# A change to a kernel

A Trainium2 kernel in raw Bass. Each change is traced through the code before it is run; then its result is given, and at the end why.

## The inputs

From the reference program:

~~~python
D_MODEL = 1024
BATCH = 1
SEQ = 256
DEPTH = 2
GRID_W = 64
CTX_LEN = 256
N_BRANCH = 3
BRANCH_W = 1024
Q_BLOCK = 128
EPS = 1e-6
ROPE_BASE = 10000.0
NEG_INF = -1e30
MLA_HEADS = 8
MLA_NOPE = 64
MLA_ROPE = 32
MLA_V = 128
MLA_Q_RANK = 384
MLA_KV_RANK = 256
DIFF_HEADS = 8
DIFF_HD = 64
DIFF_V = 2 * DIFF_HD
SWA_HEADS = 16
SWA_KV_HEADS = 4
SWA_GROUP = SWA_HEADS // SWA_KV_HEADS
SWA_HD = 64
WINDOW = 128
IN_SPLITS = (MLA_Q_RANK, MLA_KV_RANK, MLA_ROPE,
             DIFF_HEADS * 2 * DIFF_HD, DIFF_HEADS * 2 * DIFF_HD, DIFF_HEADS * DIFF_V,
             SWA_HEADS * SWA_HD, SWA_KV_HEADS * SWA_HD, SWA_KV_HEADS * SWA_HD,
             N_BRANCH * BRANCH_W, N_BRANCH * D_MODEL)
D_IN = sum(IN_SPLITS)
DEPTH_2 = 4
N_MIXERS = 3
CHUNK = 128
A_WIDTH = 2 * D_MODEL
A_GROUPS = 8
A_GROUP_DIM = A_WIDTH // A_GROUPS
HEAD_DIM = 128
B_HEADS = D_MODEL // HEAD_DIM
B_PATTERNS = ((128, 1), (512, 4), (2048, 16))
N_B_GROUPS = len(B_PATTERNS)
B_WIDTH = B_HEADS * HEAD_DIM
def setup_inputs(seed=0):
    out = dict(first_inputs(seed))
    for name, value in second_inputs(seed + 1).items():
        if name != "x":
            out[name + "_2"] = value
    return out
def setup_inputs(seed=0):
    import zlib
    import numpy as np
    out = dict(_drawn_inputs(seed))
    spreads = {}
    factors = {'b_mod': 3.304,
     'norm_g': 3.666,
     'mla_q_norm': 8.0,
     'mla_kv_norm': 8.0,
     'diff_subln': 6.383,
     'swa_sink': 8.0,
     'b_q_gain_2': 5.345,
     'b_k_gain_2': 6.35}
    for name, (base, spread) in spreads.items():
        noise = np.random.default_rng([zlib.crc32(name.encode()), seed]).standard_normal(out[name].shape)
        drawn = base * np.exp(spread * noise) if base else spread * noise
        out[name] = __import__('jax').numpy.asarray(drawn.astype(out[name].dtype))
    for name, factor in factors.items():
        out[name] = (out[name] * factor).astype(out[name].dtype)
    return out
~~~

## The kernel

This version passes the check below. Parts that the changes do not touch are left out, as marked.

~~~python
import math
from contextlib import ExitStack
import concourse.bass as bass
import numpy as np
from concourse import mybir
F32 = mybir.dt.float32
F32R = mybir.dt.float32r
ALU = mybir.AluOpType
ACT = mybir.ActivationFunctionType
AX_X = mybir.AxisListType.X
P = 128
D = 1024
KD = D // P
CTX_TILES = (0, 1)
LAT_TILES = (2, 3)
ALL_TILES = CTX_TILES + LAT_TILES
EPS = 1e-6
NEG = -1e30
QR, KVR, ROT, NOPE, MV, MH = 384, 256, 32, 64, 128, 8
MQ = NOPE + ROT
DH, DHD = 8, 64
SH, SG, SD = 16, 4, 64
OFF_QC, OFF_KV, OFF_DQ, OFF_DK, OFF_DV = 0, 384, 672, 1696, 2720
OFF_SQ, OFF_SKV, OFF_Z, OFF_GM = 3744, 4768, 5280, 8352
SKV = SG * SD
BH = 8
NBG = 3
POOLS = (2, 4, 8, 16)
# ... lines 29 to 34 stand in the diff
PT_SLOTS = 3
FIRST = 2
B_LAG = 3
CARRIERS = (("gm", 0, 0, 0), ("gm", 0, 0, 1), ("t", 0, 0, 0), ("t", 0, 0, 1),
            ("dq", 0, 0), ("dq", 0, 1), ("dk", 0, 0), ("dk", 0, 1),
            ("z", 0, 1, 1), ("gm", 0, 1, 0), ("gm", 0, 1, 1), ("t", 0, 1, 0), ("t", 0, 1, 1),
            ("sk", 0), ("sq", 0, 0), ("sq", 0, 1))
SUMMED = ((0, 4), (0, 5), (1, 0), (1, 1), (1, 2), (1, 3), (1, 4), (1, 5))
VEC = {}
_at = 0
for _name, _rows in (("b_mod", 48), ("norm_g", 16), ("q_norm", 6), ("kv_norm", 4), ("subln", 2),
                     ("gain2", 32), ("final_norm", 8)):
    VEC[_name] = _at
    _at += _rows
NVEC = _at
VEC2 = {"b_s": 0, "c_scale": 16, "b_q": 32, "b_k": 35}
NVEC2 = 38
def summed_sides(l, j):
    return (1,) if l and j > 3 else (0, 1)
class Signals:
    def __init__(self, nc, ctx, known):
        self.nc, self.ctx, self.known = nc, ctx, known
        self.sems, self.count, self.seen = {}, {}, {}
    def sem(self, name):
        if name not in self.sems:
            self.sems[name] = self.ctx.enter_context(self.nc.semaphore(name))
        return self.sems[name]
    def up(self, name, key=None):
        self.count[name] = self.count.get(name, 0) + 1
        self.seen[name, key] = (name, self.count[name])
        return self.sem(name), 1
    def same(self, name, key, other):
        self.seen[name, key] = (other, self.count[other])
    def emptying(self, name, key, job):
        self.seen[name, key] = ("emptied", job)
    def at(self, name, key=None):
        if not self.known:
            return self.sem(name), 1
        other, value = self.known[name, key]
        if other == "emptied":
            return self.emptied(value)
        return self.sem(other), value
    def nth(self, name, n):
        return self.sem(name), n
    def use_bank(self, key, bank, n):
        self.seen["bank", key] = (bank, n)
    def bank(self, key):
        return self.known["bank", key] if self.known else (0, 1)
    def filled(self, key):
        b, n = self.bank(key)
        return self.sem(f"bank{b}_filled"), n
    def emptied(self, key):
        b, n = self.bank(key)
        return self.sem(f"bank{b}_emptied"), n
    def empties(self, key):
        return self.sem(f"bank{self.bank(key)[0]}_emptied"), 1
class Unit:
    def __init__(self, kind, key, tiles, left, src, rows, col, width, **more):
        self.kind, self.key, self.tiles, self.left, self.width = kind, key, tiles, left, width
        kt = rows // P
        self.chunks = [(src, k, min(KT, kt - k), col, width) for k in range(0, kt, KT)]
        self.kt = kt
        self.more = more
        self.at = []
        self.riders = []
        self.pfirst = self.plast = None
def plan():
    steps, chunks, to_split = [], [], []
    def modulation_unit(l, j):
        return Unit("mod", ("mod", l, j), (0,), ("cond",), ("w_mod", l), D, 512 * j, 512)
    def gemm(*args, **more):
        return place(Unit(*args, **more))
    riding = [(sums, m) for sums in (modulation_unit(*lj) for lj in SUMMED) for m in range(D // (P * KT))]
    def place(u):
        u.pfirst = len(to_split)
        for n, chunk in enumerate(u.chunks):
            u.at.append(len(chunks))
            if u.kind != "mod":
                to_split.append(len(chunks))
            chunks.append(chunk)
# ... lines 115 to 224 left out
    for i in range(4):
# ... lines 226 to 231 left out
        if kind == 0:
# ... lines 233 to 246 left out
            for q in range(2):
                if q and i < 3:
                    steps.append(("turn_h2", i + 1, 0))
                gemm("add", ("x2", i, q), LAT_TILES, ("wide", i), ("a_w_out_2", j), 2048, 512 * q, 512, j=q)
# ... lines 251 to 275 left out
        else:
# ... lines 277 to 286 left out
            for q in range(2):
# ... lines 288 to 290 left out
                gemm("add", ("x2", i, q), LAT_TILES, ("wide", i), ("c_w_out_2", j), 2048, 512 * q, 512, j=q)
# ... lines 292 to 294 left out
C_PART = {"q": ("qc", slice(0, QR), 0), "kv": ("kvc", slice(QR, QR + KVR), 4)}
# ... lines 296 to 308 left out
def program(nc, dram, out, known):
    ctx = ExitStack()
    with ctx:
        S = Signals(nc, ctx, known)
# ... lines 313 to 385 left out
        IDENT = place("ident", [P, P])
# ... lines 387 to 418 left out
        banks = [ctx.enter_context(nc.psum_tensor(f"bank{b}", [P, 512], F32)) for b in range(8)]
        POOL = {"wide": (0, 1, 2, 3), "turn": (4, 5), "out": (6, 7), "turn4": (4, 5, 6, 7)}
# ... lines 421 to 430 left out
        def ps(key):
            return banks[S.bank(key)[0]]
# ... lines 433 to 451 left out
        summed = {sums.at[m] for u in units for _, sums, m in u.riders}
# ... lines 453 to 470 left out
        def left_high_low(left, k, t):
# ... lines 472 to 478 left out
            if left[0] == "wide":
# ... lines 480 to 490 left out
        def left_ready(left, k):
# ... lines 492 to 507 left out
            if left[0] == "wide":
                return S.emptied(("turn", "wide", left[1], k // 2))
# ... lines 510 to 540 left out
        def _(sp):
            def rows(name, src, at, count, which):
                sp.dma_start(ROWS[at:at + count, which, :], src).then_inc(S.sem("cond_landed"), 16)
            def weights(c):
# ... lines 545 to 548 left out
                _, _, kt, _, width = chunks[c]
                raw, (landed, _) = landing(c)
# ... lines 551 to 553 left out
            sp.dma_start(IDENT[:, :], dram["k_ident"]).then_inc(S.sem("ident_landed"), 16)
# ... lines 555 to 565 left out
        def _(pool):
# ... lines 567 to 656 left out
        def _(pe):
            turns = {p: 0 for p in POOL}
# ... lines 659 to 663 left out
            def take(pool, key):
                b = POOL[pool][turns[pool] % len(POOL[pool])]
# ... lines 666 to 681 left out
            def gemm(u, turned):
                open_banks = {}
                if u.kind == "mod":
                    j = u.key[2]
                    for n in range(len(u.chunks)):
                        if (j, n) == (2, 1):
                            select(0, 0, "wide")
                        if (j, n) == (3, 2):
                            select(0, 1, "wide")
                        for k in {(2, 2): (0,), (2, 3): (1,), (1, 3): (2,), (3, 0): (3,)}.get((j, n), ()):
                            turn(*h_piece(0, k, "turn"))
                        ride(u, n, "out" if j % 2 else "wide")
                    if j == 3:
                        for k in (4, 5):
                            turn(*h_piece(0, k, "turn"))
                    return
                for n, (src, k0, kt, col, width) in enumerate(u.chunks):
                    while late and late[0][0] <= n:
                        turn(*late.pop(0)[1])
                    if u.more.get("head") and n == 1:
                        l, r, qt = u.more["head"]
                        attend(l, r, qt, 0, FIRST)
                    if turned and turns_inside(u) and n == len(u.chunks) - 1:
                        turn_qk(turned)
                    if u.more.get("tail") and n in (1, 2):
                        l, r, qt = u.more["tail"]
                        done = len(items(l, r, qt))
                        if n == 1:
                            attend(l, r, qt, done, done + LAG)
                        else:
                            attend(l, r, qt, done + LAG, done + PV_LAG)
                    c = u.at[n]
                    pe.wait_ge(*S.at("w_low", c))
                    slot = part_of[c] % PART_SLOTS
                    for t in u.tiles:
                        if n == 0:
                            open_banks[t] = take("wide", (u.key, t))
                        b = open_banks[t]
                        for kk in range(kt):
                            k = k0 + kk
                            once(left_ready(u.left, k))
                            high, low = left_high_low(u.left, k, t)
                            o = banks[b][:, 0:width]
                            wh, wl = WH[:, slot, kk, 0:width], WL[:, slot, kk, 0:width]
                            pe.matmul(o, high, wh, start=(k == 0), stop=False)
                            pe.matmul(o, high, wl, start=False, stop=False)
                            mm = pe.matmul(o, low, wh, start=False, stop=(k == u.kt - 1))
                        if n == len(u.chunks) - 1:
                            mm.then_inc(*fills(b))
                            if t == u.tiles[-1]:
                                S.same("w_used", c, f"bank{b}_filled")
                        elif t == u.tiles[-1]:
                            mm.then_inc(*S.up("w_used", c))
                if turned and not turns_inside(u):
                    turn_qk(turned)
            def ride(u, n, pool="out"):
                c = u.at[n]
                k0 = u.chunks[n][1]
                raw, landed = landing(c)
                pe.wait_ge(*landed)
                once(left_ready(u.left, k0))
                once(S.at("banks_cleared"))
                if n == 0:
                    rider_bank[0] = take(pool, (u.key, 0))
                b = rider_bank[0]
                last = n == len(u.chunks) - 1
                for kk in range(KT):
                    for half in range(2):
                        a = 32 * (2 * kk + half)
                        mm = pe.matmul(banks[b][a:a + 2, 0:256], COND[:, k0 + kk, :],
                                       raw[:, kk, 256 * half:256 * half + 256], start=(n == 0), stop=last)
                if last:
                    mm.then_inc(*fills(b))
                    S.same("w_used", c, f"bank{b}_filled")
                else:
                    mm.then_inc(*S.up("w_used", c))
            def turn(key, parts, pool="turn", after=()):
                for event in after:
                    once(S.at(*event))
                b = take(pool, key)
                for src, col in parts:
                    p, m = src.shape
                    mm = pe.transpose(banks[b][0:m, col:col + p], src, IDENT[0:p, 0:p])
                mm.then_inc(*fills(b))
            def vectors():
                pe.wait_ge(S.sem("rows_landed"), 16 * 11)
                turn(("vec", 0), [(ROWS[0:NVEC, 0, :], 0)])
                turn(("vec", 1), [(ROWS[0:NVEC2, 1, :], 0)])
            def condition():
# ... lines 771 to 776 stand in the diff
                if l or j > 3:
                    sum_up(l, j)
                elif j > 1:
                    select(l, j, "wide")
                    if j == 3:
                        for k in (6, 7):
                            turn(*h_piece(0, k, "out"))
            def sum_up(l, j):
                pe.wait_ge(*S.at("mod_summed", (l, j)))
                once(S.at("ones"))
                b = take("turn", ("turn", "mod", l, j))
                for f in range(4):
                    for s in summed_sides(l, j):
                        mm = pe.matmul(banks[b][:, 2 * f + s:2 * f + s + 1], mod_sums(l, j)[:, s, P * f:P * f + P],
                                       ONES[:, 0:1], start=True, stop=True)
                mm.then_inc(*fills(b))
            def select(l, j, pool):
                once(S.emptied((("mod", l, j), 0)))
                once(S.at("selection"))
                b = take(pool, ("turn", "mod", l, j))
                for f in range(4):
                    mm = pe.matmul(banks[b][:, 2 * f:2 * f + 2], MODROW[0:98, P * (f % 2):P * (f % 2) + P],
                                   SEL[0:98, f // 2, :], start=True, stop=True)
                mm.then_inc(*fills(b))
            def norm(l, tiles):
                pass
            def h_piece(l, k, pool="turn4"):
                return (("turn", "h", l, k), [(XN[:, t, P * k:P * k + P], P * t) for t in ALL_TILES], pool,
                        [("normed_ctx" if t in CTX_TILES else "normed", (l, t, k // 4)) for t in ALL_TILES])
            def turn_h(l, half):
                turn_late(half, [h_piece(l, k) for k in range(4 * half, 4 * half + 4)])
            def split_h(which):
                pass
            def turn_h2(i, half):
                turn_late(1 if half else 2, [(("turn", "h2", i, k // 2),
                               [(X[:, t, P * kk:P * kk + P], 256 * (kk - k) + P * (t - 2))
                                for kk in (k, k + 1) for t in LAT_TILES], "turn4",
                               [("x_updated", (1 + i, t, half))
                                for t in LAT_TILES]) for k in (4 * half, 4 * half + 2)])
            def mla_norm(l, part, tiles):
                pass
            def turn_c(l, part, tiles):
                turn_late(3 if part == "kv" else 0,
                          [(("turn", "c", l, k), [(MC[:, t, P * k:P * k + P], P * t) for t in tiles], "turn4",
                            [("c_normed", (l, part))]) for k in C_PIECES[part]])
            def turn_qk(u):
                width, pieces = qk_parts(u)
                for t in u.tiles:
                    once(S.at("staged", (u.key, t)))
                    st = stage(stage_no[u.key, t])
                    turn(("turn", u.key, t), [(st[:, width * n:width * n + width], P * n) for n in range(pieces)],
                         "turn4")
            def qk_ready(l, r, t, h):
                q, k = {0: (("uq", l, h // 4), ("ukv", l, h // 2)), 1: (("dq", l, h // 4), ("dk", l, h // 4)),
                        2: (("sq", l, h // 8), ("sk", l))}[r]
                once(S.emptied(("turn", q, t)))
                for kt in key_tiles(t):
                    once(S.emptied(("turn", k, kt)))
            def values_ready(l, r, t, h):
                for kt in key_tiles(t):
                    once(S.emptied(({0: ("ukv", l, h // 2), 1: ("dv", l, h // 4), 2: ("sv", l)}[r], kt)))
            def attend_first(l, r, qt):
                pass
            def attend(l, r, qt, start=FIRST, stop=None):
                todo = items(l, r, qt)
                width = VALUE[r]
                for i in range(start, stop or len(todo)):
                    if i < len(todo):
                        t, h = todo[i]
                        nk = P * len(key_tiles(t))
                        qk_ready(l, r, t, h)
                        if r == 0:
                            b = take("turn4" if i < FIRST else "wide", ("s", l, r, t, h, 0))
                            pe.matmul(banks[b][:, 0:nk], QT[0:MQ, h, P * t:P * t + P], KTT[0:MQ, h, 0:nk],
                                      start=True, stop=True).then_inc(*fills(b))
                        elif r == 1 or h % 2 == 0:
                            halves = [(h, 0), (h, 1)] if r == 1 else [(h, 0), (h + 1, 0)]
                            two = [take("turn4" if i < FIRST else "wide", ("s", l, r, t, hh, m)) for hh, m in halves]
                            hq, hk = (h, h) if r == 1 else (h // 2, h // 4)
                            q_high, k_high = QH[:, hq, P * t:P * t + P], KH[:, hk, 0:nk]
                            ql = q_low(l, r, hq, 1, t).rearrange("p a c -> p (a c)")
                            kl = k_low(l, r, hk, 1, slice(0, nk)).rearrange("p a c -> p (a c)")
                            for m, b in enumerate(two):
                                a = slice(64 * m, 64 * m + 64)
                                pe.matmul(banks[b][:, 0:nk], q_high[a], k_high[a], start=True, stop=False)
                            for m, b in enumerate(two):
                                a = slice(64 * m, 64 * m + 64)
                                pe.matmul(banks[b][:, 0:nk], ql[a], k_high[a], start=False, stop=False)
                            for m, b in enumerate(two):
                                a = slice(64 * m, 64 * m + 64)
                                pe.matmul(banks[b][:, 0:nk], q_high[a], kl[a], start=False,
# ... lines 868 to 873 left out
                    if i >= PV_LAG:
# ... lines 875 to 886 left out
                        for n, kt in enumerate(kts):
                            mm = pe.matmul(banks[open_bank][:, width * gn:width * gn + width],
# ... lines 889 to 908 left out
            def gates(l, kinds):
                for s in kinds:
                    for j in range(2):
# ... lines 912 to 915 left out
                        pe.matmul(banks[b][:, :], ONES[:, :], stage(n), start=True, stop=True).then_inc(*fills(b))
# ... lines 917 to 928 left out
            def a_mix(i, j):
# ... lines 930 to 933 left out
                for t in LAT_TILES:
                    for g in range(0, 8, 2):
                        b = take("turn4", ("mix", i, t, g))
                        for q in range(2):
                            mm = pe.matmul(banks[b][:, 256 * q:256 * q + 256], WST[:, g + q, :],
                                           VV[:, t - 2, 256 * (g + q):256 * (g + q) + 256], start=True, stop=True)
                        mm.then_inc(*fills(b))
            def turn_wide(i, q):
                src = U if i in (0, 3) else YC
                pieces = [(("turn", "wide", i, k // 2),
# ... lines 944 to 952 left out
            def b_scores(i, t, h):
                nk = P * (t - 1)
                pool = "turn4" if i < FIRST else "wide"
                b = take(pool, ("bs", t, h, 0))
                for g in range(NBG):
# ... lines 958 to 960 left out
                    o = banks[b][:, nk * g:nk * g + nk] if not (g == 2 and t == 3) else banks[b][:, 0:nk]
# ... lines 962 to 971 left out
            def b_attend():
# ... lines 973 to 978 left out
                for i in range(FIRST, len(todo) + B_LAG + 1):
# ... lines 980 to 989 left out
                    if i > B_LAG:
# ... lines 991 to 999 left out
                        for q in range(3 * n):
                            mm = pe.matmul(banks[open_bank][:, P * (h % 4):P * (h % 4) + P], pt[:, P * q:P * q + P],
# ... lines 1002 to 1015 left out
            def c_pool(q):
# ... lines 1017 to 1019 left out
                for h in range(2):
                    b = take("turn4", ("turn", "pool", 2 * q + h))
                    for n in range(2):
                        c = 512 * q + P * (2 * h + n)
                        o = banks[b][:, 256 * n:256 * n + 256]
# ... lines 1025 to 1042 left out
        def _(act):
# ... lines 1044 to 1048 left out
            def load_table(func):
                n = tables[0]
                tables[0] += 1
                nc.scalar.activation(UNUSED[:, n:n + 1], IDENT[:, 0:1], func)
# ... lines 1053 to 1055 left out
            def prepare(upto):
                while prepared[0] < min(upto, len(to_split)):
                    n = prepared[0]
                    c = to_split[n]
                    _, _, kt, _, width = chunks[c]
# ... lines 1061 to 1327 left out
            def turn_piece(u, n):
                width, pieces = qk_parts(u)
                for t in u.tiles[n:n + 1]:
# ... lines 1331 to 1340 left out
                    hi, _, scale = parted(u, t)
# ... lines 1342 to 1445 left out
            def turn_wide(i, q):
                for h in range(2):
                    k = 4 * q + 2 * h
                    key = ("turn", "wide", i, k // 2)
# ... lines 1450 to 1504 left out
        def _(dve):
# ... lines 1506 to 1510 left out
            carried = {sums.at[m] - 1: (sums.at[m], sums, m) for u in units for _, sums, m in u.riders}
# ... lines 1512 to 1514 left out
            def prepare(upto):
                while prepared[0] < min(upto, len(to_split)):
                    c = to_split[prepared[0]]
                    _, _, kt, _, width = chunks[c]
                    dve.wait_ge(*S.at("w_high", c))
                    s = prepared[0] % PART_SLOTS
                    raw, _ = landing(c)
# ... lines 1522 to 1738 left out
            def condition():
                for b in POOL["wide"][0:2] + POOL["out"]:
                    ins = v.memset(banks[b][:, :], 0.0)
                ins.then_inc(*S.up("banks_cleared"))
                dve.wait_ge(S.sem("ident_landed"), 16)
                for half in range(2):
                    ins = v.tensor_tensor(SEL[:, half, :], IDENT[:, 32 * half:32 * half + 2],
                                          IDENT[:, 64 + 32 * half:66 + 32 * half], ALU.add)
# ... lines 1747 to 1876 left out
            def mla_norm(l, part, tiles):
                _, cols, at = C_PART[part]
# ... lines 1879 to 2049 left out
            def gate_diagonals(l, kinds):
                for s in kinds:
                    for j in range(2):
                        st = stage(2 * s + j)
                        for q in range(4):
                            f = 2 * KD + 4 * j + q
                            ins = v.tensor_scalar(st[:, P * q:P * q + P], IDENT[:, :], MODV[:, l, f, s:s + 1], None, ALU.mult)
# ... lines 2057 to 2099 left out
            def turn_wide(i, q):
                for h in range(2):
                    k = 4 * q + 2 * h
                    key = ("turn", "wide", i, k // 2)
# ... lines 2104 to 2222 left out
def kernel(**inputs):
# ... lines 2224 to 2232 left out
    _, known = built(None)
    nc, _ = built(known)
    r = _run(nc, [arrays], core_ids=[0])
    return r.results[0]["out_0_dram"]
~~~

## The check

Each version is built for the chip and then run in the instruction-level simulator with its race detector on. The run must end, and the outputs must be finite and agree with the reference within bounds. A version can fail by a data race, a semaphore race, a deadlock, NaN or inf, wrong values, a read of memory that it has not written, or a refusal by the build. The simulator fills memory that was never written with NaN and refuses most reads of bytes that still belong to an earlier tile.

## Change 1, to the kernel above

~~~diff
--- before.py
+++ after.py
@@ -29,6 +29,7 @@
 RAW_SLOTS = 5
 PART_SLOTS = 4
 KT = 2
+WARM_UP = 26
 FIRST_LANDING = (7, 11, 8, 12, 5, 9, 6, 10, 0, 1, 2, 3, 4, 8, 12, 11, 0, 1, 2, 3, 4)
 LAG = 3
 PV_LAG = LAG + 2
@@ -771,6 +772,8 @@
                 pe.wait_ge(S.sem("cond_landed"), 32)
                 pe.wait_ge(S.sem("ident_landed"), 16)
                 turn("cond", [(ROWS[0:2 * KD, 2, :], 0)])
+                for _ in range(WARM_UP):
+                    pe.matmul(banks[POOL["out"][1]][:, 0:P], IDENT[:, :], IDENT[:, :], start=True, stop=True)
             def small():
                 pass
             def modulation(l, j):
~~~

### Trace

1. The diff has two hunks.
 - Hunk one adds the constant `WARM_UP = 26`. It touches no memory.
 - Hunk two, in the PE's `condition()`, adds 26 matmuls after `turn("cond", ...)`. Each reads IDENT as both operands and writes `banks[POOL["out"][1]][:, 0:P]`, that is bank 7, 128 partitions, columns 0 to 127. They add no wait, no increment and no `take`.

2. Operands. `IDENT = place("ident", [P, P])` serves as a 128-column stationary operand and a 128-column moving operand. The output is 128 fp32 columns, 512 bytes of a 2 KiB bank, written by TensorE into PSUM. IDENT's bytes come from `sp.dma_start(IDENT[:, :], dram["k_ident"]).then_inc(S.sem("ident_landed"), 16)`, and `condition()` executes `pe.wait_ge(S.sem("ident_landed"), 16)` before the new lines. The read is of landed data; this closes.

3. The loop by hand. Trip 0, trip 13 and trip 25 all write bank 7, columns 0 to 127, with `start=True, stop=True`. Each therefore overwrites with the identity product and does not add. All are on TensorE; the Trainium skill's PSUM page says MATMULs start and complete in program order, so these writes do not disorder one another, nor a later PE matmul into bank 7. No semaphore counts change, so the recorded values in `Signals` for `bank7_filled` and `bank7_emptied` stay as they were.

4. Who else touches bank 7 this early? The DVE's `condition()` opens with `for b in POOL["wide"][0:2] + POOL["out"]: ins = v.memset(banks[b][:, :], 0.0)`. With POOL["wide"][0:2] = (0, 1) and POOL["out"] = (6, 7), the trips clear banks 0, 1, 6 and 7. The last trip is a write of all 512 columns of bank 7 on all partitions. Its completion is published by `ins.then_inc(*S.up("banks_cleared"))`.

5. Question: does anything make the warm-up wait for that memset? The PE's wait on it is `once(S.at("banks_cleared"))`, printed in `ride`, before a rider's matmul into a bank. The new matmuls have no such line. The waits printed before them are `cond_landed` at 32 and `ident_landed` at 16. `ident_landed` is raised by SP's DMA, and `cond_landed` by SP's row loads through `rows`. Neither is raised by the DVE after its memset.

6. Question: could the transpose just before, `turn("cond", ...)`, order it through its bank? It calls `take("turn", key)`, giving bank 4 or 5, never 7. Part of `take` is left out. Were it to wait for an earlier emptying of bank 4 or 5, that emptying would belong to an earlier step than `condition()`, so it would not prove the memset done. The emptying of "cond" itself can only follow the transpose, and nothing between the transpose and the warm-up waits for it. The step order is in left-out lines, but an earlier `ride` is not plausible, since it reads COND, which comes from this very transpose.

7. Question: does the opposite order hold, memset after warm-up? Before the memset the DVE's `condition()` prints no wait; `dve.wait_ge(S.sem("ident_landed"), 16)` comes after it, and the warm-up increments nothing. So neither order is enforced. On a typical schedule the memset may finish while the DMAs are still landing, but that is timing and not a dependency. The PSUM page states that a TensorE write and a VectorE write in one bank and quadrant at once raise a collision; here all four quadrants of bank 7 are shared.

8. Values, in case the race were not counted. If the warm-up lands last, bank 7 holds an identity in columns 0 to 127 where zeros were meant. `ride` writes rows a to a+1 for a = 0, 32, 64, 96 with `start=(n == 0)`, so those rows are overwritten at first. Other rows would be finite ones and zeros, and `select` multiplies them by SEL rows built from IDENT columns 0, 1, 32, 33, 64, 65, 96 and 97, which are zero at the remaining rows. Outputs would likely stay right, with no NaN.

9. Deadlock: no added wait exists, so no cycle arises. Space: no allocation grows.

10. Weighing. Operands, counts and values hold up. The fault is bank 7: 26 TensorE writes against the VectorE memset, ordered by no printed semaphore, since the warm-up bypasses both `take` and `banks_cleared`. The forecast is that the race detector reports this pair. The only reservation is an unseen wait in the omitted lines.

Verdict before the run: it fails with a data race (chance of passing: 7 in 100).

### Result

The version failed with a data race.

~~~text
PsumBankConflict: PSUM bank conflict (core 0): PE WRITE(bank7) and the earlier DVE WRITE(bank7) both use PSUM bank 7, partitions 0-31, and nothing orders them: the earlier instruction is DVE instruction #4 and engine PE is only synchronized with DVE instructions through #0.
Prior Instruction I-20587 : DVE Memset out=[dt.float32@bank7_set:[[512, 128], [1, 512]]] mode=Const constant=0  update:S[banks_cleared]++1
Current Instruction I-1611 :  PE Matmult out=[dt.float32@bank7_set:[[512, 128], [1, 128]]] in=[dt.float32@ident_105_set:[[128, 128], [1, 128]], dt.float32@ident_105_set:[[128, 128], [1, 128]]] start_tensor_calc=True stop_tensor_calc=True tile_size=(128, 128) tile_position=(0, 0) 
~~~

## Trying a fix

Step 5 found it: nothing makes the warm-up wait. DVE instruction #4, whose update is `banks_cleared++1`, is the bank 7 memset; the PE Matmult is synchronized with DVE only through #0. The repair makes the warm-up wait for `banks_cleared`, as `ride` does.

~~~diff
--- before.py
+++ after.py
@@ -773,4 +773,5 @@
                 pe.wait_ge(S.sem("ident_landed"), 16)
                 turn("cond", [(ROWS[0:2 * KD, 2, :], 0)])
+                once(S.at("banks_cleared"))
                 for _ in range(WARM_UP):
                     pe.matmul(banks[POOL["out"][1]][:, 0:P], IDENT[:, :], IDENT[:, :], start=True, stop=True)
~~~

The last memset, on bank 7, raises `banks_cleared`, so the wait orders it before all 26 matmuls. The DVE prints no wait ahead of that memset in `condition()`, so a cycle is unlikely, and no count changes. The identity left in bank 7 is finite; `ride` overwrites its own rows and `SEL` zeroes the others. What remains is a left-out early use of bank 7 or the unseen body of `once`. Chance of passing: 93 in 100.

The patched version passed the check.

The pass confirms that the `banks_cleared` wait orders the warm-up after the bank 7 memset and brings in no deadlock; the patched version was not run on a chip. This cures the fault and keeps all 26 matmuls. It gives up any overlap of the warm-up with the four memsets. The loop could instead write a bank that they do not clear, such as bank 2, which this run did not test.

## Why change 1 failed

The rule is the one on the Trainium skill's PSUM page: accesses of TensorE and VectorE to one bank and quadrant need an order. Before the change, `once(S.at("banks_cleared"))` in `ride` gave it. That page says that an actual overlap on the chip raises `PSUM_COLLISION` and that the VectorE write is mostly dropped; whether these two would overlap there was not tried.

The trace in hindsight. The forecast was right. Step 4 finds the memset and step 5 decides the case. Step 6 rested on left-out lines of `take` and on the step order; the message settles that doubt for this pair. Step 8 treats only the case where the warm-up lands last, and its recount of the rows and of the `SEL` columns holds. That step and the try both take it that `MODROW`, which `select` reads, is filled from the riders' bank; the lines that fill it are left out. The patched version takes the opposite risk, an identity always left in bank 7, and its pass agrees with step 8 that this does no harm. The case of an actual overlap is not covered by that step.

To carry over. When scratch matmuls are added to a PSUM bank outside the kernel's own allocation, list the accesses of every other engine to that bank, reads and initial memsets included, and find for each the dependency that orders it before or after the new matmuls.
